# A change to a kernel

A Trainium2 kernel in Tile for eight cores. Each change is traced through the code before it is run; then its result is given, and at the end why.

## The inputs

From the reference program:

~~~python
D_MODEL = 1024
BATCH = 1
SEQ = 512
DEPTH = 2
HEAD_DIM = 64
BLOCK = 128
A_HEADS = 8
A_PATTERNS = ((128, 1), (512, 4), (2048, 16))
A_WIDTH = A_HEADS * HEAD_DIM
B_HEADS = 4
B_QK_DIM = HEAD_DIM
B_V_DIM = 2 * HEAD_DIM
B_WIDTH = B_HEADS * B_V_DIM
C_HEADS = 8
C_Q_RANK = 768
C_KV_RANK = 256
C_NOPE = 64
C_ROPE = 32
C_V = 64
C_WIDTH = C_HEADS * C_V
ROPE_THETA = 10000.0
REL_BUCKETS = 32
REL_MAX_DIST = 2048
IN_SIZES = (A_WIDTH, A_WIDTH, A_WIDTH,
            2 * B_HEADS * B_QK_DIM, 2 * B_HEADS * B_QK_DIM, B_WIDTH,
            C_Q_RANK, C_KV_RANK, C_ROPE)
D_IN = 3 * A_WIDTH + 4 * B_HEADS * B_QK_DIM + B_WIDTH + C_Q_RANK + C_KV_RANK + C_ROPE
N_BRANCH = 3
FFN_HIDDEN = -(-8 * D_MODEL // (3 * 256)) * 256
EPS = 1e-6
NEG = -1e30
kernel_name = 'hybrid_gated_dilated_diff_mla_block'
_drawn_inputs = setup_float32
def setup_float32(seed: int = 0) -> dict:
    key = jax.random.key(0)
    ks = jax.random.split(key, 24)
    f32 = jnp.float32
    def nrm(k, shape, scale):
        return jax.random.normal(k, shape, f32) * scale
    def gain(k, shape):
        return 1.0 + 0.05 * jax.random.normal(k, shape, f32)
    return {
        'x': nrm(ks[0], (BATCH, SEQ, D_MODEL), 1.0),
        'rel_bias_table': nrm(ks[1], (REL_BUCKETS, A_HEADS + B_HEADS), 0.5),
        'ln_mix_g': gain(ks[2], (DEPTH, D_MODEL)),
        'w_in': nrm(ks[3], (DEPTH, D_MODEL, D_IN), D_MODEL ** -0.5),
        'lambda_q1': nrm(ks[4], (DEPTH, B_QK_DIM), 0.1),
        'lambda_k1': nrm(ks[5], (DEPTH, B_QK_DIM), 0.1),
        'lambda_q2': nrm(ks[6], (DEPTH, B_QK_DIM), 0.1),
        'lambda_k2': nrm(ks[7], (DEPTH, B_QK_DIM), 0.1),
        'diff_subln_g': gain(ks[8], (DEPTH, B_V_DIM)),
        'mla_q_norm_g': gain(ks[9], (DEPTH, C_Q_RANK)),
        'w_uq': nrm(ks[10], (DEPTH, C_Q_RANK, C_HEADS * (C_NOPE + C_ROPE)), C_Q_RANK ** -0.5),
        'mla_kv_norm_g': gain(ks[11], (DEPTH, C_KV_RANK)),
        'w_ukv': nrm(ks[12], (DEPTH, C_KV_RANK, C_HEADS * (C_NOPE + C_V)), C_KV_RANK ** -0.5),
        'w_gate': nrm(ks[13], (DEPTH, D_MODEL, N_BRANCH * D_MODEL), D_MODEL ** -0.5),
        'b_gate': nrm(ks[14], (DEPTH, N_BRANCH * D_MODEL), 0.1),
        'w_br_a': nrm(ks[15], (DEPTH, A_WIDTH, D_MODEL), A_WIDTH ** -0.5),
        'w_br_b': nrm(ks[16], (DEPTH, B_WIDTH, D_MODEL), B_WIDTH ** -0.5),
        'w_br_c': nrm(ks[17], (DEPTH, C_WIDTH, D_MODEL), C_WIDTH ** -0.5),
        'w_o': nrm(ks[18], (DEPTH, D_MODEL, D_MODEL), D_MODEL ** -0.5),
        'ln_ffn_g': gain(ks[19], (DEPTH, D_MODEL)),
        'w_ffn_gate': nrm(ks[20], (DEPTH, D_MODEL, FFN_HIDDEN), D_MODEL ** -0.5),
        'w_ffn_up': nrm(ks[21], (DEPTH, D_MODEL, FFN_HIDDEN), D_MODEL ** -0.5),
        'w_ffn_down': nrm(ks[22], (DEPTH, FFN_HIDDEN, D_MODEL), FFN_HIDDEN ** -0.5),
        'final_norm_g': gain(ks[23], (D_MODEL,)),
    }
def setup_float32(seed=0):
    import zlib
    import numpy as np
    out = dict(_drawn_inputs(seed))
    spreads = {}
    factors = {'mla_q_norm_g': 8.0, 'mla_kv_norm_g': 5.442}
    for name, (base, spread) in spreads.items():
        noise = np.random.default_rng([zlib.crc32(name.encode()), seed]).standard_normal(out[name].shape)
        drawn = base * np.exp(spread * noise) if base else spread * noise
        out[name] = __import__('jax').numpy.asarray(drawn.astype(out[name].dtype))
    for name, factor in factors.items():
        out[name] = (out[name] * factor).astype(out[name].dtype)
    return out
def setup_inputs():
    return {k: jnp.asarray(v).astype(jnp.bfloat16) for k, v in setup_float32(0).items()}
~~~

## The kernel

This version passes the check below. Parts that the changes do not touch are left out, as marked.

~~~python
import math
import numpy as np
from concourse import bass, mybir
AX8 = ("core_a", "core_b", "hbm")
F32 = mybir.dt.float32
F32R = mybir.dt.float32r
F16 = mybir.dt.float16
BF = mybir.dt.bfloat16
ALU = mybir.AluOpType
ACT = mybir.ActivationFunctionType
AXL = mybir.AxisListType
NEG = -1e30
def input_shard_spec():
    s3 = (None, None, AX8)
    return {
        "x": s3, "w_o": s3, "w_br_a": s3, "w_br_b": s3, "w_br_c": s3,
        "w_ffn_gate": s3, "w_ffn_up": s3, "w_uq": s3, "w_ukv": s3,
        "w_ffn_down": (None, AX8, None),
        "ln_mix_g": (None, AX8), "ln_ffn_g": (None, AX8),
        "mla_q_norm_g": (None, AX8), "mla_kv_norm_g": (None, AX8),
        "final_norm_g": (AX8,),
    }
def _bucket(d):
    d = np.maximum(d, 0)
    lr = (np.log(np.maximum(d, 1).astype(np.float32) / np.float32(16)) / np.float32(math.log(2048 / 16))).astype(np.float32)
    large = np.minimum(16 + (lr * np.float32(16)).astype(np.int32), 31)
    return np.where(d < 16, d, large)
def _consts():
    e = np.arange(640)
    d = 511 - e
    b = _bucket(d)
    oh = np.zeros((34, 640), np.float32)
    oh[b, e] = 8.0
    c = ((d >= 0) & (d <= 128)).astype(np.float64) + ((d >= 0) & (d % 4 == 0)) + ((d >= 0) & (d % 16 == 0))
    oh[32] = np.where(c > 0, 8.0 * np.log(np.maximum(c, 1.0)), NEG)
    oh[33] = np.where(d >= 0, 0.0, NEG)
    pos = np.arange(512, dtype=np.float32)
    inv = np.float32(10000.0) ** (-np.arange(0, 32, 2, dtype=np.float32) / np.float32(32))
    ang = (pos[:, None] * inv[None, :]).astype(np.float32)
    cos, sin = np.cos(ang), np.sin(ang)
    cs = np.concatenate([cos, cos], 1).reshape(4, 128, 32).transpose(1, 0, 2).reshape(128, 128)
    sn = np.concatenate([-sin, sin], 1).reshape(4, 128, 32).transpose(1, 0, 2).reshape(128, 128)
    p = np.arange(128)
    mask = np.where(p[:, None] >= p[None, :], 0.0, NEG)
    pack = np.concatenate([np.eye(128), cs, sn, mask, np.eye(128)[::-1]], 1).astype(np.float32)
    return oh, pack
def kernel(tc, ins, outs):
    nc = tc.nc
    ins = {k: v[(slice(None),) * len(v.shape)] for k, v in ins.items()}
    pid = nc.partition_id()
    oh_np, pack_np = _consts()
    oh_d = nc.inline_tensor(oh_np, name="oh_c")
    pack_d = nc.inline_tensor(pack_np, name="pack_c")
    g_dram = nc.dram_tensor("g_bias", [2, 640], F32)
    from contextlib import ExitStack
    with ExitStack() as es:
        wp = es.enter_context(tc.sbuf_pool(name="wp", bufs=1))
        cp = es.enter_context(tc.sbuf_pool(name="cp", bufs=1))
        tp = es.enter_context(tc.sbuf_pool(name="tp", bufs=2))
        pm = es.enter_context(tc.psum_pool(name="pm", bufs=3))
        pa = es.enter_context(tc.psum_pool(name="pa", bufs=2))
        p1 = es.enter_context(tc.psum_pool(name="p1", bufs=1))
        def mm(name):
            return pm.tile([128, 512], F32, name=name, tag="mm")
        def sm_(name):
            return p1.tile([128, 512], F32, name=name, tag="sm")
        xt = cp.tile([128, 4, 128], BF, name="xt")
        nc.sync.dma_start(out=xt[:], in_=ins["x"][0].rearrange("(a p) f -> p a f", p=128))
        pack = cp.tile([128, 640], F32, name="pack")
        nc.scalar.dma_start(out=pack[:], in_=pack_d[:, :])
        gb = cp.tile([128, 16], BF, name="gb")
        nc.vector.memset(gb[:], 0.0)
        nc.scalar.dma_start(out=gb[:, 0:2], in_=ins["ln_mix_g"].rearrange("l p -> p l"))
        nc.scalar.dma_start(out=gb[0:96, 2:4], in_=ins["mla_q_norm_g"].rearrange("l p -> p l"))
        nc.scalar.dma_start(out=gb[96:128, 2:4], in_=ins["mla_kv_norm_g"].rearrange("l p -> p l"))
        tabs = cp.tile([32, 2], BF, name="tabs")
        tab = ins["rel_bias_table"]
        oh = cp.tile([34, 640], F32, name="oh")
        lt = cp.tile([1, 4, 2, 64], BF, name="lt")
# ... lines 80 to 82 left out
        def load_small():
            nc.sync.dma_start(out=gb[:, 4:6], in_=ins["ln_ffn_g"].rearrange("l p -> p l"))
            nc.sync.dma_start(out=gb[:, 6:7], in_=ins["final_norm_g"].rearrange("(p o) -> p o", o=1))
            nc.sync.dma_start(out=gb[:, 7:9], in_=ins["diff_subln_g"].rearrange("l p -> p l"))
            for br in range(3):
                nc.sync.dma_start(out=gb[:, 9 + 2 * br:11 + 2 * br],
                                  in_=ins["b_gate"][:, bass.ds(pid * 128 + 1024 * br, 128)].rearrange("l p -> p l"))
            for j, n in enumerate(("lambda_q1", "lambda_k1", "lambda_q2", "lambda_k2")):
                nc.sync.dma_start(out=lt[:, j], in_=ins[n].unsqueeze(0))
        def kp(ap):
            return ap.rearrange("(k p) c -> p k c", p=128)
        W = []
        for l in range(2):
            w = {}
            for n, sh in (("c", [128, 8, 128]), ("q", [128, 8, 128]), ("k", [128, 8, 128]), ("v", [128, 8, 256]),
                          ("g", [128, 3, 8, 128]), ("u", [128, 8, 256]), ("ac", [128, 8, 128]), ("b", [128, 4, 128]),
                          ("o", [128, 8, 128]), ("fg", [128, 8, 384]), ("fu", [128, 8, 384]), ("fd", [128, 3, 1024])):
                w[n] = W[0][n] if l and n[0] == "f" else wp.tile(sh, BF, name=f"w{n}{l}")
            W.append(w)
        def dep(dma, gate):
            if gate is not None:
                tc.add_manual_dep(dma.ins, gate.ins.name,
                                  mybir.DependencyInfo(mybir.DependencyClass.Sync, mybir.DependencyReason.DATA), reason="throttle")
        def load(l, names, gate=None):
            w = W[l]
            wi = ins["w_in"][l]
            def ld(out, in_):
                dep(nc.sync.dma_start(out=out, in_=in_), gate)
            for n in names:
                if n == "c":
                    ld(w["c"][:, :, 0:96], kp(wi[:, bass.ds(pid * 96 + 3072, 96)]))
                    ld(w["c"][:, :, 96:128], kp(wi[:, bass.ds(pid * 32 + 3840, 32)]))
                elif n == "q":
                    ld(w["q"][:, :, 0:64], kp(wi[:, bass.ds(pid * 64, 64)]))
                    ld(w["q"][:, :, 64:128], kp(wi[:, bass.ds(pid * 64 + 1536, 64)]))
                elif n == "k":
                    ld(w["k"][:, :, 0:64], kp(wi[:, bass.ds(pid * 64 + 512, 64)]))
                    ld(w["k"][:, :, 64:128], kp(wi[:, bass.ds(pid * 64 + 2048, 64)]))
                elif n == "v":
                    ld(w["v"][:, :, 0:128], kp(wi[:, bass.ds((pid // 2) * 128 + 2560, 128)]))
                    ld(w["v"][:, :, 128:192], kp(wi[:, bass.ds(pid * 64 + 1024, 64)]))
                    ld(w["v"][:, :, 192:224], kp(wi[:, 4096:4128]))
                    nc.vector.tensor_copy(out=w["v"][:, :, 224:240], in_=w["v"][:, :, 208:224])
                    nc.vector.tensor_copy(out=w["v"][:, :, 240:256], in_=w["v"][:, :, 192:208])
                elif n == "u":
                    ld(w["u"][0:96, :, 0:96], ins["w_uq"][l].rearrange("(k p) c -> p k c", p=96))
                    ld(w["u"][96:128, :, 128:256], ins["w_ukv"][l].rearrange("(k p) c -> p k c", p=32))
                    nc.vector.tensor_copy(out=w["u"][0:96, :, 96:112], in_=w["u"][0:96, :, 80:96])
                    nc.vector.tensor_copy(out=w["u"][0:96, :, 112:128], in_=w["u"][0:96, :, 64:80])
                elif n == "g":
                    for br in range(3):
                        ld(w["g"][:, br], kp(ins["w_gate"][l][:, bass.ds(pid * 128 + 1024 * br, 128)]))
                elif n == "ac":
                    ld(w["ac"][0:64], ins["w_br_a"][l].rearrange("(k p) c -> p k c", p=64))
                    ld(w["ac"][64:128], ins["w_br_c"][l].rearrange("(k p) c -> p k c", p=64))
                elif n == "b":
                    ld(w["b"][:], kp(ins["w_br_b"][l]))
                elif n == "o":
                    ld(w["o"][:], kp(ins["w_o"][l]))
                elif n == "fg":
                    ld(w["fg"][:, :, 0:352], kp(ins["w_ffn_gate"][l]))
                elif n == "fu":
                    ld(w["fu"][:, :, 0:352], kp(ins["w_ffn_up"][l]))
                elif n == "fd":
                    ld(w["fd"][:, 0:2], ins["w_ffn_down"][l][0:256].rearrange("(k p) c -> p k c", p=128))
                    ld(w["fd"][0:96, 2], ins["w_ffn_down"][l][256:352])
        load(0, ["c"])
        warm = cp.tile([128, 1], F32, name="warm")
# ... lines 151 to 155 left out
        idbf = cp.tile([128, 128], BF, name="idbf")
        nc.vector.tensor_copy(out=idbf[:], in_=id32)
        id16 = cp.tile([128, 128], F16, name="id16")
        nc.vector.tensor_copy(out=id16[:], in_=id32)
        ones16 = cp.tile([128, 128], F16, name="ones16")
        nc.vector.memset(ones16[:], 1.0)
        onesbf = cp.tile([128, 2], BF, name="onesbf")
        nc.vector.memset(onesbf[:], 1.0)
        sel = cp.tile([128, 2], BF, name="sel")
# ... lines 165 to 167 left out
        mh = cp.tile([128, 8], F32, name="mh")
        nc.vector.memset(mh[:], -0.5)
        inv_n = cp.tile([128, 2, 2], F32, name="inv_n")
        nc.vector.memset(inv_n[:, :, 0:1], 1.0 / 768)
        nc.vector.memset(inv_n[:, :, 1:2], 1.0 / 256)
        gv = cp.tile([128, 16], F32, name="gv")
        nc.vector.tensor_copy(out=gv[:, 0:4], in_=gb[:, 0:4])
        H = range(2)
        def pair(name, sh, dt):
            return [cp.tile(sh, dt, name=f"{name}{h}") for h in H]
        X = pair("X", [128, 256], F32)
        xg_all = pair("xg_all", [128, 8, 256], F16)
        st_all = pair("st_all", [128, 8, 2], F32)
        cq_all = pair("cq_all", [128, 8, 256], F16)
        cst_all = pair("cst_all", [128, 8, 4], F32)
        ob_all = pair("ob_all", [128, 8, 32], F16)
        yb_all = pair("yb_all", [128, 8, 4, 32], F16)
        yac_all = pair("yac_all", [128, 8, 256], F16)
        mg_all = pair("mg_all", [128, 8, 256], F16)
        xf_all = pair("xf_all", [128, 8, 256], F16)
        sf_all = pair("sf_all", [128, 8, 2], F32)
        pt_all = cq_all
        h2 = pair("h2", [128, 8, 256], F16)
        part = h2
        so_all = pair("so_all", [128, 8, 2], F32)
        xo_all = xg_all
        tab_ab = cp.tile([128, 2, 512], F32, name="tab_ab")
        tab_c = cp.tile([128, 512], F32, name="tab_c")
        TB = {"A": tab_ab[:, 0], "B": tab_ab[:, 1], "C": tab_c[:]}
        nlam = cp.tile([128, 2], F32, name="nlam")
        shared = [t[:] for g in (xg_all, st_all, cq_all, cst_all, ob_all, yb_all, yac_all, mg_all, xf_all, sf_all, so_all) for t in g]
        cc = es.enter_context(tc.collective(replica_groups=[list(range(8))], shared_outs=shared, sems=48))
        semi = iter(cc.sems)
        def gather(dst, src, pat="R p f -> S p R f"):
            s = next(semi)
            cc.remote_dma_broadcast_einops(dst, src, remote_sem=s, repeat=pat)
            cc.wait_inc(s, 16, acquire=[dst])
        def a2a(dst, src, pat):
            s = next(semi)
            cc.remote_dma_broadcast_einops(dst, src, remote_sem=s, rearrange=pat)
            cc.wait_inc(s, 16, acquire=[dst])
        gate = {}
        KV = []
        for l in range(2):
            kA = cp.tile([128, 512], F16, name=f"kA{l}")
            kB = cp.tile([128, 512], F16, name=f"kB{l}")
            V = cp.tile([128, 4, 320], F16, name=f"V{l}")
            Q = cp.tile([128, 512], F16, name=f"Q{l}")
            kcat = cp.tile([128, 4, 96], F32, name=f"kcat{l}")
            KV.append((Q, kA, kB, V, kcat))
        def zeros(l):
            Q, kA, kB, V, kcat = KV[l]
            e = nc.vector if l else nc.gpsimd
            e.memset(W[l]["u"][:], 0.0)
            e.memset(kA[64:128, :], 0.0)
            e.memset(kB[0:64, :], 0.0)
            e.memset(V[:, :, 192:256], 0.0)
        zeros(0)
        for h in H:
            px = mm("px")
            for a in range(2):
                nc.tensor.matmul(px[:, 128 * a:128 * a + 128], xt[:, 2 * h + a], idbf[:], start=True, stop=True)
            nc.vector.tensor_copy(out=X[h][:], in_=px[:, 0:256])
        def ffn_pads():
            if True:
                nc.vector.memset(W[0]["fg"][:, :, 352:384], 0.0)
                nc.vector.memset(W[0]["fu"][:, :, 352:384], 0.0)
                nc.vector.memset(W[0]["fd"][96:128, 2, :], 0.0)
        gate = {}
        tabr = []
        def prep_bias1():
            tabsel = cp.tile([34, 2], F32, name="tabsel")
            sel34 = cp.tile([34, 2], F32, name="sel34")
            nc.vector.tensor_copy(out=tabsel[0:32, :], in_=tabs[:])
            nc.vector.tensor_copy(out=tabsel[32:34, :], in_=pack[0:2, 0:2])
            gsb = cp.tile([2, 640], F32, name="gsb")
            for a, b in ((0, 512), (512, 640)):
                gp = mm("gps")
                nc.tensor.matmul(gp[0:2, 0:b - a], tabsel[:], oh[:, a:b], start=True, stop=True)
                nc.vector.tensor_copy(out=gsb[:, a:b], in_=gp[0:2, 0:b - a])
            nc.sync.dma_start(out=g_dram[:, :], in_=gsb[:])
            base = g_dram[:, :]
            src = bass.AP(base.tensor, 0, [[1, 128], [640, 2], [1, 512]])
            for j in range(2):
                tr = tp.tile([128, 512], F32, name="tr", tag="L")
                nc.sync.dma_start(out=tr[:], in_=src[:, j])
                tabr.append(tr)
        def prep_bias2():
            i0 = nc.vector.tensor_copy(out=gv[:, 4:16], in_=gb[:, 4:16])
            dep(i0, gate["kv", 0, 0])
            for l in range(2):
                li = 0.8 - 0.6 * math.exp(-0.3 * l)
                nc.vector.tensor_scalar(gv[:, 7 + l:8 + l], gv[:, 7 + l:8 + l], 1.0 - li, None, op0=ALU.mult)
            nc.vector.tensor_scalar(gv[:, 9:15], gv[:, 9:15], 0.5, None, op0=ALU.mult)
            for j in range(2):
                tr = tabr[j]
                fl = mm("flip")
                nc.tensor.matmul(fl[:], pack[:, 512:640], tr[:], start=True, stop=True)
                nc.vector.tensor_copy(out=tab_ab[:, j], in_=fl[:])
            nc.vector.memset(tab_c[:, 0:384], 0.0)
            nc.vector.tensor_copy(out=tab_c[:, 384:512], in_=pack[:, 384:512])
            lp = cp.tile([1, 2, 2, 64], F32, name="lp")
            for j in range(2):
                i1 = nc.vector.tensor_tensor(out=lp[:, j], in0=lt[:, 2 * j], in1=lt[:, 2 * j + 1], op=ALU.mult)
                dep(i1, gate["kv", 0, 0])
            ls = cp.tile([1, 2, 2], F32, name="ls")
            nc.vector.tensor_reduce(out=ls[:], in_=lp[:], axis=AXL.X, op=ALU.add)
            le = cp.tile([1, 2, 2], F32, name="le")
            nc.scalar.activation(le[:], ls[:], ACT.Exp)
            ln = cp.tile([1, 2], F32, name="ln")
            nc.vector.tensor_tensor(out=ln[:], in0=le[:, 1], in1=le[:, 0], op=ALU.subtract)
            for l in range(2):
                li = 0.8 - 0.6 * math.exp(-0.3 * l)
                nc.vector.tensor_scalar(ln[:, l:l + 1], ln[:, l:l + 1], -li, None, op0=ALU.add)
            one1 = cp.tile([1, 128], F32, name="one1")
            nc.vector.memset(one1[:], 1.0)
            lps = mm("lps")
            nc.tensor.matmul(lps[:, 0:2], one1[:], ln[:], start=True, stop=True)
            nc.vector.tensor_copy(out=nlam[:], in_=lps[:, 0:2])
        def rsqrt(x, n, name):
            r = tp.tile([128, n], F32, name=name, tag=name)
            nc.gpsimd.tensor_tensor(out=r[:], in0=x, in1=mh[:, 0:n], op=ALU.pow)
            return r
        def send_x(h, gcol, dst, st_dst):
            xg = tp.tile([128, 256], F16, name="xg", tag="xg")
            g = nc.vector.tensor_scalar(xg[:], X[h][:], gv[:, gcol:gcol + 1], None, op0=ALU.mult)
            gather(dst[h][:], xg[:])
            send_stats(h, st_dst)
            return g
        def send_stats(h, st_dst):
            sq = tp.tile([128, 256], BF, name="sq", tag="sq")
            nc.scalar.activation(sq[:], X[h][:], ACT.Square)
            ps = sm_("ssq")
            for a in range(2):
                nc.tensor.matmul(ps[:, a:a + 1], sq[:, 128 * a:128 * a + 128], onesbf[:, 0:1], start=True, stop=True)
            st = tp.tile([128, 2], F32, name="st", tag="st")
            nc.vector.tensor_copy(out=st[:], in_=ps[:, 0:2])
            gather(st_dst[h][:], st[:])
        def rstd_tok(st_all_h, name, hx):
            s = tp.tile([128, 2], F32, name=name + "s", tag=name + "s" + hx)
            nc.vector.tensor_reduce(out=s[:], in_=st_all_h[:].rearrange("p r a -> p a r"), axis=AXL.X, op=ALU.add)
            ms = tp.tile([128, 2], F32, name=name + "m", tag=name + "m" + hx)
            nc.vector.tensor_scalar(ms[:], s[:], 1.0 / 1024, 1e-6, op0=ALU.mult, op1=ALU.add)
            r = rsqrt(ms[:], 2, name + "r" + hx)
            return ms, r
        def rstd_bcast(r, name, dt, hx):
            ps = sm_("rb_ps")
            for a in range(2):
                dg = tp.tile([128, 128], F16, name="dg", tag="dg")
                nc.vector.tensor_scalar(dg[:], id16[:], r[:, a:a + 1], None, op0=ALU.mult)
                nc.tensor.matmul(ps[:, 128 * a:128 * a + 128], ones16[:], dg[:], start=True, stop=True)
            rb = tp.tile([128, 256], dt, name=name, tag=name + hx)
            nc.scalar.copy(rb[:], ps[:, 0:256])
            return rb
        def attn(i, q_ap, k_ap, tb, scale, v_fn, o_evac):
            n = 128 * (i + 1)
            S = pa.tile([128, 512], F32, name="S", tag="s")
            nc.tensor.matmul(S[:, 0:n], q_ap, k_ap(n), start=True, stop=True)
            L = tp.tile([128, 512], F32, name="L", tag="L")
            nm = tp.tile([128, 1], F32, name="nm", tag="nm")
            nc.vector.tensor_tensor_reduce(out=L[:, 0:n], in0=S[:, 0:n], in1=tb[:, 512 - n:512], scale=-scale,
                                           scalar=3e38, op0=ALU.add, op1=ALU.min, accum_out=nm[:])
            P = tp.tile([128, 512], F16, name="P", tag="P")
            sm = tp.tile([128, 1], F32, name="sm", tag="sm")
            nc.scalar.activation(P[:, 0:n], L[:, 0:n], ACT.Exp, bias=nm[:], scale=-1.0, accum_out=sm[:])
            rs = tp.tile([128, 1], F32, name="rs", tag="rs")
            nc.vector.reciprocal(rs[:], sm[:])
            dg = tp.tile([128, 128], F16, name="dga", tag="dga")
            nc.vector.tensor_scalar(dg[:], id16[:], rs[:], None, op0=ALU.mult)
            PT = p1.tile([128, 512], F32, name="PT", tag="pt")
            for kb in range(i + 1):
                nc.tensor.matmul(PT[:, 128 * kb:128 * kb + 128], P[:, 128 * kb:128 * kb + 128], dg[:], start=True, stop=True)
            pt = tp.tile([128, 512], F16, name="pts", tag="pts")
            nc.scalar.copy(pt[:, 0:n], PT[:, 0:n])
            O = p1.tile([128, 512], F32, name="O", tag="o")
            for kb in range(i + 1):
                nc.tensor.matmul(O[:, 0:128], v_fn(kb), pt[:, 128 * kb:128 * kb + 128], start=(kb == 0), stop=(kb == i))
            o_evac(O)
        st8 = [dict(), dict()]
        def C(l, h):
            w = W[l]
            pc = mm("pc")
            for R in range(8):
                nc.tensor.matmul(pc[:, 0:256], w["c"][:, R], xg_all[h][:, R], start=(R == 0), stop=(R == 7))
            cg = tp.tile([128, 256], F16, name="cg", tag="cg")
            gate["c", l, h] = nc.scalar.activation(cg[:], pc[:, 0:256], ACT.Copy, scale=gv[:, 2 + l:3 + l])
            gather(cq_all[h][:], cg[:])
            sq = tp.tile([128, 256], BF, name="sqc", tag="sqc")
            nc.scalar.activation(sq[:], pc[:, 0:256], ACT.Square)
            ps = sm_("cssq")
            for a in range(2):
                nc.tensor.matmul(ps[:, 2 * a:2 * a + 2], sq[:, 128 * a:128 * a + 128], sel[:], start=True, stop=True)
            st = tp.tile([128, 4], F32, name="cst", tag="cst")
            nc.vector.tensor_copy(out=st[:], in_=ps[:, 0:4])
            gather(cst_all[h][:], st[:])
        def N(l, h):
            st8[h]["msx"], st8[h]["rx"] = rstd_tok(st_all[h], "rx", str(h))
            st8[h]["rbx"] = rstd_bcast(st8[h]["rx"], "rbx", F32, str(h))
        def QK(l, h):
# ... lines 367 to 379 left out
        def VV(l, h):
# ... lines 381 to 383 left out
            kr = tp.tile([128, 2, 64], F32, name="kr", tag="kr")
# ... lines 385 to 393 left out
        def rope(out, x, xs, h):
            t1 = tp.tile([128, 2, 32], F32, name="t1", tag="t1")
            t2 = tp.tile([128, 2, 32], F32, name="t2", tag="t2")
            nc.vector.tensor_tensor(out=t1[:], in0=x, in1=rcs[:, 2 * h:2 * h + 2], op=ALU.mult)
            nc.vector.tensor_tensor(out=t2[:], in0=xs, in1=rsn[:, 2 * h:2 * h + 2], op=ALU.mult)
            return nc.vector.tensor_tensor(out=out, in0=t1[:], in1=t2[:], op=ALU.add)
        def B(l, h):
            Q, kA, kB, V, kcat = KV[l]
            oB = tp.tile([128, 256], F16, name="oB", tag="oB")
            def ev(O, a):
                gate["b", l, h] = nc.scalar.copy(oB[:, 128 * a:128 * a + 128], O[:, 0:128])
            for a in range(2):
                i = 2 * h + a
                attn(i, Q[:, 128 * i:128 * i + 128], lambda n: kB[:, 0:n], TB["B"], 0.125,
                     lambda kb: V[:, kb, 0:128], lambda O, a=a: ev(O, a))
            a2a(ob_all[h][:], oB[:], "R p (S f) -> S p R f")
        def A(l, h):
            Q, kA, kB, V, kcat = KV[l]
            yac = st8[h]["yac"] = tp.tile([128, 256], F16, name="yac", tag="yac")
            for a in range(2):
                i = 2 * h + a
                attn(i, Q[:, 128 * i:128 * i + 128], lambda n: kA[:, 0:n], TB["A"], 0.125,
                     lambda kb: V[:, kb, 128:256],
                     lambda O, a=a: nc.scalar.copy(yac[0:64, 128 * a:128 * a + 128], O[0:64, 0:128]))
        def BC(l, h):
            ob = tp.tile([128, 4, 32], F32, name="ob", tag="ob")
# ... lines 420 to 422 left out
            sq = tp.tile([128, 128], BF, name="sqb", tag="sqb")
# ... lines 424 to 426 left out
            ms = tp.tile([128, 1], F32, name="msb", tag="msb")
            nc.vector.tensor_scalar(ms[:], ps[:, 0:1], 1.0 / 128, 1e-6, op0=ALU.mult, op1=ALU.add)
            r = rsqrt(ms[:], 1, "rb1")
            dg = tp.tile([128, 128], F16, name="dgb", tag="dgb")
# ... lines 431 to 433 left out
            yb = tp.tile([128, 128], F16, name="yb", tag="yb")
# ... lines 435 to 438 left out
        def G(l, h):
            w = W[l]
            for br in range(3):
                pg = mm("pg")
                for R in range(8):
                    nc.tensor.matmul(pg[:, 0:256], w["g"][:, br, R], xg_all[h][:, R], start=(R == 0), stop=(R == 7))
                z = tp.tile([128, 256], F32, name="z", tag="z")
                nc.vector.tensor_tensor(out=z[:], in0=pg[:, 0:256], in1=st8[h]["rbx"][:], op=ALU.mult)
                t = tp.tile([128, 256], F16, name=f"tg{br}", tag=f"tg{br}")
                nc.scalar.activation(t[:], z[:], ACT.Tanh, bias=gv[:, 9 + 2 * br + l:10 + 2 * br + l], scale=0.5)
                st8[h]["tg", br] = t
        def U(l, h):
# ... lines 451 to 453 left out
            s = tp.tile([128, 2, 2], F32, name="cs_s", tag="cs_s")
# ... lines 455 to 457 left out
            ms = tp.tile([128, 2, 2], F32, name="cs_m", tag="cs_m")
# ... lines 459 to 462 left out
            qc = tp.tile([128, 2, 128], F32, name="qc", tag="qc")
# ... lines 464 to 481 left out
        def CA(l, h):
            Q, kA, kB, V, kcat = KV[l]
            qCT, kCT = KC[l]
            yac = st8[h]["yac"]
            for a in range(2):
                i = 2 * h + a
                attn(i, qCT[:, 128 * i:128 * i + 128], lambda n: kCT[:, 0:n], TB["C"], 96.0 ** -0.5,
                     lambda kb: V[:, kb, 192:320],
                     lambda O, a=a: nc.scalar.copy(yac[64:128, 128 * a:128 * a + 128], O[64:128, 0:128]))
            gather(yac_all[h][:], yac[:])
        def BR(l, h):
            w = W[l]
            tg = [st8[h]["tg", br] for br in range(3)]
            mt = tp.tile([128, 256], F32, name="mt", tag="mt")
            m2 = tp.tile([128, 256], F32, name="m2", tag="m2")
            m3 = tp.tile([128, 256], F32, name="m3", tag="z")
            mg = tp.tile([128, 256], F16, name="mg", tag="mg")
# ... lines 499 to 511 left out
        def O_(l, h):
            w = W[l]
            po = mm("po")
            for R in range(8):
                nc.tensor.matmul(po[:, 0:256], w["o"][:, R], mg_all[h][:, R], start=(R == 0), stop=(R == 7))
            nc.vector.scalar_tensor_tensor(out=X[h][:], in0=po[:, 0:256], scalar=0.5, in1=X[h][:], op0=ALU.mult, op1=ALU.add)
            gate["xf", l, h] = send_x(h, 4 + l, xf_all, sf_all)
        def FN(l, h):
            _, rf = rstd_tok(sf_all[h], "rf", str(h))
            rb = rstd_bcast(rf, "rbf", F16, str(h))
            for c in range(2):
                nc.vector.tensor_tensor(out=h2[h][:, 4 * c:4 * c + 4], in0=xf_all[h][:, 4 * c:4 * c + 4],
                                        in1=rb[:].unsqueeze(1).to_broadcast([128, 4, 256]), op=ALU.mult)
        def FG(l, h):
            w = W[l]
            hid = st8[h]["hid"] = tp.tile([128, 3, 256], F16, name="hid", tag="hid")
            for m in range(3):
# ... lines 529 to 531 left out
                t = tp.tile([128, 256], F16, name="ft", tag="ft")
                nc.scalar.activation(t[:], pg[:, 0:256], ACT.Tanh, scale=0.5)
                sg = tp.tile([128, 256], F32, name="sg", tag="sg")
# ... lines 535 to 539 left out
        def FD(l, h):
            w = W[l]
            hid = st8[h]["hid"]
            for s2 in range(4):
# ... lines 544 to 551 left out
                else:
                    nc.vector.tensor_scalar(o, pd[:], 0.5, None, op0=ALU.mult)
            a2a(pt_all[h][:], part[h][:], "R p S f -> S p R f")
        def R_(l, h):
            pr = mm("pr")
            for R in range(8):
                nc.tensor.matmul(pr[:, 0:256], id16[:], pt_all[h][:, R], start=(R == 0), stop=(R == 7))
            nc.vector.tensor_tensor(out=X[h][:], in0=pr[:, 0:256], in1=X[h][:], op=ALU.add)
            if l == 0:
                gate["xg", 1, h] = send_x(h, 1, xg_all, st_all)
        def F1(h):
            xg = tp.tile([128, 256], F16, name="xg", tag="xg")
            nc.vector.tensor_scalar(xg[:], X[h][:], gv[:, 6:7], None, op0=ALU.mult)
            pf = mm("pf")
            for a in range(2):
                nc.tensor.matmul(pf[:, 128 * a:128 * a + 128], xg[:, 128 * a:128 * a + 128], id16[:], start=True, stop=True)
            fx = tp.tile([128, 256], F16, name="fx", tag="fx")
            nc.vector.tensor_copy(out=fx[:], in_=pf[:, 0:256])
            gather(xo_all[h][:], fx[:])
            send_stats(h, so_all)
        def F2(h):
            _, r = rstd_tok(so_all[h], "ro", str(h))
            xv = xo_all[h][:].rearrange("p r (a f) -> p a r f", a=2)
            for a in range(2):
                ot = tp.tile([128, 8, 128], BF, name="ot", tag="L")
                nc.vector.tensor_scalar(ot[:], xv[:, a], r[:, a:a + 1], None, op0=ALU.mult)
                (nc.sync if a else nc.scalar).dma_start(out=outs[0][0, 256 * h + 128 * a:256 * h + 128 * a + 128, :],
                                                        in_=ot[:].rearrange("p r f -> p (r f)"))
        KC = []
        for l in range(2):
            KC.append((cp.tile([96, 512], F32R, name="qCT", tag="qCT"), cp.tile([96, 512], F32R, name="kCT", tag="kCT")))
        es.enter_context(tc.manual_schedule(engines={mybir.EngineType.Pool, mybir.EngineType.SP}))
        load(0, ["q", "k"])
        g0 = send_x(0, 0, xg_all, st_all)
        prep_bias1()
        load(0, ["v"])
        load_small()
        g1 = send_x(1, 0, xg_all, st_all)
        C(0, 0)
        N(0, 0)
# ... lines 592 to 597 left out
        ffn_pads()
        load(0, ["g"], gate["c", 0, 1])
        for l in range(2):
            if l:
# ... lines 602 to 636 left out
            if l == 0:
                load(1, ["k", "v"], gate["xf", 0, 1])
            FD(l, 0)
            FN(l, 1)
            if l == 0:
                load(1, ["u", "g"], gate["pt", 0, 0])
            R_(l, 0)
            FG(l, 1)
            if l:
                F1(0)
            else:
                load(1, ["ac", "b", "o"], gate["xg", 1, 0])
                C(1, 0)
                N(1, 0)
                QK(1, 0)
                VV(1, 0)
            FD(l, 1)
            R_(l, 1)
        F2(0)
        F1(1)
        F2(1)
~~~

## The check

Each version is built for the chip and then run in the instruction-level simulator with its race detector on. The run must end, and the outputs must be finite and agree with the reference within bounds. A version can fail by a data race, a semaphore race, a deadlock, NaN or inf, wrong values, a read of memory that it has not written, or a refusal by the build. The simulator fills memory that was never written with NaN and refuses most reads of bytes that still belong to an earlier tile. Tile gives a tile its slot at its first write; tiles of one tag take their slots in the order in which the code first writes them, while other ready work may be reordered; a deadlock over slots is found when the kernel is built.

## Change 1, to the kernel above

~~~diff
--- before.py
+++ after.py
@@ -44,6 +44,230 @@
     mask = np.where(p[:, None] >= p[None, :], 0.0, NEG)
     pack = np.concatenate([np.eye(128), cs, sn, mask, np.eye(128)[::-1]], 1).astype(np.float32)
     return oh, pack
+class _Tile:
+    def __init__(self, plan, tag, bufs, fixed, psum):
+        self.plan, self.tag, self.bufs, self.fixed, self.psum = plan, tag, bufs, fixed, psum
+        self.buf = 0 if fixed else None
+        self.acc = []
+    def __getitem__(self, key):
+        return _View(self, (("__getitem__", (key,)),))
+class _View:
+    def __init__(self, tile, ops):
+        self.tile, self.ops = tile, ops
+    def _add(self, name, *a, **k):
+        return _View(self.tile, self.ops + ((name, a, k),))
+    def __getitem__(self, key):
+        return _View(self.tile, self.ops + (("__getitem__", (key,)),))
+    def rearrange(self, *a, **k):
+        return self._add("rearrange", *a, **k)
+    def unsqueeze(self, d):
+        return self._add("unsqueeze", d)
+    def to_broadcast(self, s):
+        return self._add("to_broadcast", s)
+    def bitcast(self, dt):
+        return self._add("bitcast", dt)
+    def real(self, buf=None):
+        x = self.tile.bufs[self.tile.buf if buf is None else buf]
+        for o in self.ops:
+            x = getattr(x, o[0])(*o[1], **(o[2] if len(o) > 2 else {}))
+        return x
+def _region(ap):
+    dims = [list(d) for d in ap.ap]
+    ps, pc = dims[0]
+    p0, f0 = (ap.offset // ps, ap.offset % ps) if ps else (0, ap.offset)
+    idx = np.zeros(1, np.int64) + f0
+    for s, c in dims[1:]:
+        idx = (idx[:, None] + s * np.arange(c)[None, :]).reshape(-1)
+    return p0, p0 + pc, np.unique(idx)
+def _size(ap):
+    n = 1
+    for s, c in list(ap.ap)[1:]:
+        n *= c
+    return n
+class _Node:
+    __slots__ = ("eng", "call", "args", "kw", "preds", "succs", "dur", "lat", "fifo", "pri", "tiles", "start", "end", "ins", "gates", "npred",
+                 "ready", "self_lat")
+class _Eng:
+    def __init__(self, plan, name):
+        self._p, self._n = plan, name
+    def __getattr__(self, meth):
+        def f(*a, **k):
+            return self._p.op(self._n, meth, a, k)
+        return f
+class _Plan:
+    def __init__(self, nc, tc):
+        self.nc, self.tc = nc, tc
+        self.nodes, self.tags, self.cc, self.sems = [], {}, None, None
+        for n in ("tensor", "vector", "scalar", "gpsimd", "sync"):
+            setattr(self, n, _Eng(self, n))
+    def fixed(self, real):
+        return _Tile(self, None, [real], True, False)
+    def tile(self, tag, bufs, psum=False):
+        return _Tile(self, tag, bufs, False, psum)
+    def op(self, eng, meth, a, k, outs=None):
+        nd = _Node()
+        nd.eng, nd.call, nd.args, nd.kw, nd.gates = eng, meth, a, k, []
+        nd.preds, nd.succs, nd.tiles, nd.fifo, nd.ins = set(), [], [], 0.0, None
+        views = [v for v in list(a) + list(k.values()) if isinstance(v, _View)]
+        out = [k["out"]] if "out" in k else [a[0]]
+        if k.get("accum_out") is not None:
+            out.append(k["accum_out"])
+        out = [o for o in out if isinstance(o, _View)]
+        n = len(self.nodes)
+        for v in views:
+            wr = any(v is o for o in out)
+            p0, p1, idx = _region(v.real(0))
+            t = v.tile
+            if not t.fixed and t not in nd.tiles:
+                nd.tiles.append(t)
+            for (m, q0, q1, jdx, w2, e2) in t.acc:
+                if not (wr or w2) or m == n:
+                    continue
+                if t.psum and (eng != e2 or eng == "tensor"):
+                    nd.preds.add(m)
+                elif p0 < q1 and q0 < p1 and np.intersect1d(idx, jdx, assume_unique=True).size:
+                    nd.preds.add(m)
+            t.acc.append((n, p0, p1, idx, wr, eng))
+        self._cost(nd, out, views)
+        self.nodes.append(nd)
+        return n
+    def _cost(self, nd, out, views):
+        e = nd.eng
+        nd.lat, nd.self_lat = 0.2, 0.0
+        o = out[0].real(0) if out else None
+        N = _size(o) if o is not None else 0
+        src = [v for v in views if not any(v is x for x in out)]
+        if nd.call == "send":
+            nd.dur, nd.lat = 0.05, 0.4
+            s = nd.args[1].real(0)
+            nd.fifo = _size(s) * 128 * (8 if nd.args[2] == "repeat" else 1) * (2 if s.dtype == F16 else 4) / 340e3
+        elif nd.call == "dma_start":
+            ap = nd.kw["in_"] if isinstance(nd.kw["out"], _View) else nd.kw["out"]
+            ap = ap.real(0) if isinstance(ap, _View) else ap
+            b = 1
+            for s, c in list(ap.ap):
+                b *= c
+            b *= 4 if ap.dtype == F32 else 2
+            run = list(ap.ap)[-1]
+            nd.dur, nd.lat = 0.6, 2.3
+            nd.fifo = b / (330e3 if run[0] == 1 and run[1] >= 256 else 175e3)
+        elif e == "tensor":
+            dts = [v.real(0).dtype for v in src]
+            nd.dur = N * (4 if F32 in dts else 1) / 2150.0 + 0.003
+        elif e == "vector":
+            r = [v.real(0).dtype for v in src]
+            ps = any(v.tile.psum for v in views)
+            f = 1.0 if ps or F32 in r else (0.3 if nd.call != "tensor_tensor" else 0.55)
+            nd.dur, nd.self_lat = 0.07 + N * f / 960.0, 0.13
+        elif e == "scalar":
+            extra = sum(isinstance(nd.kw.get(x), _View) for x in ("bias", "scale", "accum_out"))
+            nd.dur, nd.self_lat = 0.06 + N / 1200.0 + 0.12 * extra, 0.13
+        else:
+            nd.dur = (0.35 + 0.16 * N) if nd.call == "tensor_tensor" else 0.1 + N / 900.0
+    def gather(self, dst, src, mode, pat):
+        return self.op("gpsimd", "send", (dst, src, mode, pat), {})
+    def solve(self):
+        import heapq
+        N = self.nodes
+        for i, nd in enumerate(N):
+            for g in nd.gates:
+                nd.preds.add(g)
+            for m in nd.preds:
+                N[m].succs.append(i)
+        for i in range(len(N) - 1, -1, -1):
+            nd = N[i]
+            nd.pri = nd.dur + max((N[s].pri + (nd.fifo + nd.lat if N[s].eng != nd.eng or nd.fifo else nd.self_lat) for s in nd.succs), default=0)
+            nd.npred, nd.ready = len(nd.preds), 0.0
+        left, owner, bfree = {}, {}, {}
+        uses = {}
+        for nd in N:
+            for t in nd.tiles:
+                uses[id(t)] = uses.get(id(t), 0) + 1
+        cand = {e: set() for e in ("tensor", "vector", "scalar", "gpsimd", "sync")}
+        free = {e: 0.0 for e in cand}
+        fifo = 0.0
+        for i, nd in enumerate(N):
+            if not nd.npred:
+                cand[nd.eng].add(i)
+        order = []
+        def earliest(i):
+            nd = N[i]
+            t = nd.ready
+            for x in nd.tiles:
+                if x.buf is None:
+                    best = None
+                    for b in range(len(x.bufs)):
+                        key = (x.tag, b)
+                        if owner.get(key) is None:
+                            f = bfree.get(key, 0.0)
+                            best = f if best is None else min(best, f)
+                    if best is None:
+                        return None
+                    t = max(t, best)
+            return t
+        while any(cand.values()):
+            best = None
+            for e, c in cand.items():
+                lo = []
+                for i in c:
+                    t = earliest(i)
+                    if t is not None:
+                        lo.append((max(t, free[e]), -N[i].pri, i))
+                if not lo:
+                    continue
+                x = min(lo)
+                if best is None or x[:2] < best[0][:2]:
+                    best = (x, e)
+            assert best is not None, "no buffer can be freed"
+            (t, _, i), e = best
+            nd = N[i]
+            cand[e].discard(i)
+            for x in nd.tiles:
+                if x.buf is None:
+                    bs = [(bfree.get((x.tag, b), 0.0), b) for b in range(len(x.bufs)) if owner.get((x.tag, b)) is None]
+                    x.buf = min(bs)[1]
+                    owner[(x.tag, x.buf)] = x
+                    left[id(x)] = [uses[id(x)], 0.0]
+            nd.start = t
+            free[e] = t + nd.dur
+            nd.end = t + nd.dur
+            if nd.fifo:
+                fifo = max(fifo, nd.end + 0.35) + nd.fifo
+                nd.end = fifo
+            for x in nd.tiles:
+                l = left[id(x)]
+                l[0] -= 1
+                l[1] = max(l[1], nd.end + nd.lat)
+                if not l[0]:
+                    owner[(x.tag, x.buf)] = None
+                    bfree[(x.tag, x.buf)] = l[1]
+            for s in nd.succs:
+                sn = N[s]
+                sn.npred -= 1
+                sn.ready = max(sn.ready, nd.end + (nd.lat if sn.eng != nd.eng or nd.fifo else nd.self_lat))
+                if not sn.npred:
+                    cand[sn.eng].add(s)
+            order.append(i)
+        assert len(order) == len(N)
+        self.order = sorted(order, key=lambda i: (N[i].start, order.index(i))) if False else order
+    def issue(self):
+        nc, tc, N = self.nc, self.tc, self.nodes
+        def r(v):
+            return v.real() if isinstance(v, _View) else v
+        for i in self.order:
+            nd = N[i]
+            if nd.call == "send":
+                dst, src = r(nd.args[0]), r(nd.args[1])
+                s = next(self.sems)
+                nd.ins = self.cc.remote_dma_broadcast_einops(dst, src, remote_sem=s, **{nd.args[2]: nd.args[3]})
+                self.cc.wait_inc(s, 16, acquire=[dst])
+                continue
+            f = getattr(getattr(nc, nd.eng), nd.call)
+            nd.ins = f(*[r(v) for v in nd.args], **{k: r(v) for k, v in nd.kw.items()})
+            for g in nd.gates:
+                if N[g].eng != nd.eng or N[g].call == "dma_start":
+                    tc.add_manual_dep(nd.ins.ins, N[g].ins.ins.name,
+                                      mybir.DependencyInfo(mybir.DependencyClass.Sync, mybir.DependencyReason.DATA), reason="throttle")
 def kernel(tc, ins, outs):
     nc = tc.nc
     ins = {k: v[(slice(None),) * len(v.shape)] for k, v in ins.items()}
@@ -54,16 +278,34 @@
     g_dram = nc.dram_tensor("g_bias", [2, 640], F32)
     from contextlib import ExitStack
     with ExitStack() as es:
-        wp = es.enter_context(tc.sbuf_pool(name="wp", bufs=1))
-        cp = es.enter_context(tc.sbuf_pool(name="cp", bufs=1))
-        tp = es.enter_context(tc.sbuf_pool(name="tp", bufs=2))
-        pm = es.enter_context(tc.psum_pool(name="pm", bufs=3))
-        pa = es.enter_context(tc.psum_pool(name="pa", bufs=2))
-        p1 = es.enter_context(tc.psum_pool(name="p1", bufs=1))
+        sb = es.enter_context(tc.sbuf_pool(name="sb", bufs=1))
+        pp = es.enter_context(tc.psum_pool(name="pp", bufs=1))
+        rnc, nc = nc, _Plan(nc, tc)
+        class cp:
+            @staticmethod
+            def tile(sh, dt, name, tag=None):
+                if tag in nc.tags:
+                    return nc.tags[tag]
+                t = nc.fixed(sb.tile(sh, dt, name=name))
+                if tag:
+                    nc.tags[tag] = t
+                return t
+        wp = cp
+        BUFS = {"sg": 6}
+        class tp:
+            @staticmethod
+            def tile(sh, dt, name, tag):
+                if tag not in nc.tags:
+                    nc.tags[tag] = [sb.tile(sh, dt, name=f"{tag}_{j}") for j in range(BUFS.get(tag, 2))]
+                return nc.tile(tag, nc.tags[tag])
+        PS = {t: [pp.tile([128, 512], F32, name=f"ps_{t}{j}") for j in range(n)]
+              for t, n in (("mm", 3), ("s", 2), ("pt", 1), ("so", 2))}
+        def ps_(tag):
+            return nc.tile("P" + tag, PS[tag], True)
         def mm(name):
-            return pm.tile([128, 512], F32, name=name, tag="mm")
+            return ps_("mm")
         def sm_(name):
-            return p1.tile([128, 512], F32, name=name, tag="sm")
+            return ps_("so")
         xt = cp.tile([128, 4, 128], BF, name="xt")
         nc.sync.dma_start(out=xt[:], in_=ins["x"][0].rearrange("(a p) f -> p a f", p=128))
         pack = cp.tile([128, 640], F32, name="pack")
@@ -99,10 +341,9 @@
                           ("o", [128, 8, 128]), ("fg", [128, 8, 384]), ("fu", [128, 8, 384]), ("fd", [128, 3, 1024])):
                 w[n] = W[0][n] if l and n[0] == "f" else wp.tile(sh, BF, name=f"w{n}{l}")
             W.append(w)
-        def dep(dma, gate):
+        def dep(n, gate):
             if gate is not None:
-                tc.add_manual_dep(dma.ins, gate.ins.name,
-                                  mybir.DependencyInfo(mybir.DependencyClass.Sync, mybir.DependencyReason.DATA), reason="throttle")
+                nc.nodes[n].gates.append(gate)
         def load(l, names, gate=None):
             w = W[l]
             wi = ins["w_in"][l]
@@ -195,17 +436,11 @@
         tab_c = cp.tile([128, 512], F32, name="tab_c")
         TB = {"A": tab_ab[:, 0], "B": tab_ab[:, 1], "C": tab_c[:]}
         nlam = cp.tile([128, 2], F32, name="nlam")
-        shared = [t[:] for g in (xg_all, st_all, cq_all, cst_all, ob_all, yb_all, yac_all, mg_all, xf_all, sf_all, so_all) for t in g]
-        cc = es.enter_context(tc.collective(replica_groups=[list(range(8))], shared_outs=shared, sems=48))
-        semi = iter(cc.sems)
+        shared = [t[:].real() for g in (xg_all, st_all, cq_all, cst_all, ob_all, yb_all, yac_all, mg_all, xf_all, sf_all, so_all) for t in g]
         def gather(dst, src, pat="R p f -> S p R f"):
-            s = next(semi)
-            cc.remote_dma_broadcast_einops(dst, src, remote_sem=s, repeat=pat)
-            cc.wait_inc(s, 16, acquire=[dst])
+            return nc.gather(dst, src, "repeat", pat)
         def a2a(dst, src, pat):
-            s = next(semi)
-            cc.remote_dma_broadcast_einops(dst, src, remote_sem=s, rearrange=pat)
-            cc.wait_inc(s, 16, acquire=[dst])
+            return nc.gather(dst, src, "rearrange", pat)
         gate = {}
         KV = []
         for l in range(2):
@@ -240,17 +475,20 @@
             sel34 = cp.tile([34, 2], F32, name="sel34")
             nc.vector.tensor_copy(out=tabsel[0:32, :], in_=tabs[:])
             nc.vector.tensor_copy(out=tabsel[32:34, :], in_=pack[0:2, 0:2])
-            gsb = cp.tile([2, 640], F32, name="gsb")
+            gst = []
             for a, b in ((0, 512), (512, 640)):
                 gp = mm("gps")
                 nc.tensor.matmul(gp[0:2, 0:b - a], tabsel[:], oh[:, a:b], start=True, stop=True)
-                nc.vector.tensor_copy(out=gsb[:, a:b], in_=gp[0:2, 0:b - a])
-            nc.sync.dma_start(out=g_dram[:, :], in_=gsb[:])
+                gsb = tp.tile([128, 512], F32, name="gsb", tag="L")
+                nc.vector.tensor_copy(out=gsb[0:2, 0:b - a], in_=gp[0:2, 0:b - a])
+                gst.append(nc.sync.dma_start(out=g_dram[:, a:b], in_=gsb[0:2, 0:b - a]))
             base = g_dram[:, :]
             src = bass.AP(base.tensor, 0, [[1, 128], [640, 2], [1, 512]])
             for j in range(2):
                 tr = tp.tile([128, 512], F32, name="tr", tag="L")
-                nc.sync.dma_start(out=tr[:], in_=src[:, j])
+                ld = nc.sync.dma_start(out=tr[:], in_=src[:, j])
+                dep(ld, gst[0])
+                dep(ld, gst[1])
                 tabr.append(tr)
         def prep_bias2():
             i0 = nc.vector.tensor_copy(out=gv[:, 4:16], in_=gb[:, 4:16])
@@ -321,7 +559,7 @@
             return rb
         def attn(i, q_ap, k_ap, tb, scale, v_fn, o_evac):
             n = 128 * (i + 1)
-            S = pa.tile([128, 512], F32, name="S", tag="s")
+            S = ps_("s")
             nc.tensor.matmul(S[:, 0:n], q_ap, k_ap(n), start=True, stop=True)
             L = tp.tile([128, 512], F32, name="L", tag="L")
             nm = tp.tile([128, 1], F32, name="nm", tag="nm")
@@ -334,12 +572,12 @@
             nc.vector.reciprocal(rs[:], sm[:])
             dg = tp.tile([128, 128], F16, name="dga", tag="dga")
             nc.vector.tensor_scalar(dg[:], id16[:], rs[:], None, op0=ALU.mult)
-            PT = p1.tile([128, 512], F32, name="PT", tag="pt")
+            PT = ps_("pt")
             for kb in range(i + 1):
                 nc.tensor.matmul(PT[:, 128 * kb:128 * kb + 128], P[:, 128 * kb:128 * kb + 128], dg[:], start=True, stop=True)
             pt = tp.tile([128, 512], F16, name="pts", tag="pts")
             nc.scalar.copy(pt[:, 0:n], PT[:, 0:n])
-            O = p1.tile([128, 512], F32, name="O", tag="o")
+            O = ps_("so")
             for kb in range(i + 1):
                 nc.tensor.matmul(O[:, 0:128], v_fn(kb), pt[:, 128 * kb:128 * kb + 128], start=(kb == 0), stop=(kb == i))
             o_evac(O)
@@ -573,14 +811,13 @@
             _, r = rstd_tok(so_all[h], "ro", str(h))
             xv = xo_all[h][:].rearrange("p r (a f) -> p a r f", a=2)
             for a in range(2):
-                ot = tp.tile([128, 8, 128], BF, name="ot", tag="L")
-                nc.vector.tensor_scalar(ot[:], xv[:, a], r[:, a:a + 1], None, op0=ALU.mult)
+                ot = h2[h][:, 4 * a:4 * a + 4].rearrange("p r f -> p (r f)").rearrange("p (r f) -> p r f", f=128).bitcast(BF)
+                nc.vector.tensor_scalar(ot, xv[:, a], r[:, a:a + 1], None, op0=ALU.mult)
                 (nc.sync if a else nc.scalar).dma_start(out=outs[0][0, 256 * h + 128 * a:256 * h + 128 * a + 128, :],
-                                                        in_=ot[:].rearrange("p r f -> p (r f)"))
+                                                        in_=ot.rearrange("p r f -> p (r f)"))
         KC = []
         for l in range(2):
             KC.append((cp.tile([96, 512], F32R, name="qCT", tag="qCT"), cp.tile([96, 512], F32R, name="kCT", tag="kCT")))
-        es.enter_context(tc.manual_schedule(engines={mybir.EngineType.Pool, mybir.EngineType.SP}))
         load(0, ["q", "k"])
         g0 = send_x(0, 0, xg_all, st_all)
         prep_bias1()
@@ -655,3 +892,8 @@
         F2(0)
         F1(1)
         F2(1)
+        nc.solve()
+        with tc.collective(replica_groups=[list(range(8))], shared_outs=shared, sems=48) as cc:
+            nc.cc, nc.sems = cc, iter(cc.sems)
+            with tc.manual_schedule():
+                nc.issue()
~~~

### Trace

1. Hunks in order.
- Hunk 1 adds `_Tile`, `_View`, `_region`, `_Node` and `_Plan`: every `nc.<engine>` call is recorded, ordered by `solve`, then emitted by `issue`.
- Hunk 2 replaces five pools by `sb` and `pp`. Each `tp` tag becomes two named tiles (`sg` six). PSUM becomes `mm` 3, `s` 2, `pt` 1, `so` 2.
- Hunk 3 makes `dep` append a gate.
- Hunk 4 turns `gather` and `a2a` into recorded sends.
- Hunk 5 stages `gsb` through tag `L`, with two stores and two gated loads.
- Hunk 6 takes `S`, `PT`, `O` from `ps_`.
- Hunk 7 puts `ot` into `h2`.
- Hunk 8 moves the collective and the manual schedule to the end.

2. PSUM. 3+2+1+2 = 8 tiles of 512 fp32, one 2 KiB bank each. The Trainium skill gives 8 banks per partition, so it fits exactly. Before: 3+2 plus `sm`, `pt`, `o` = 8. `O` and the statistics tiles now share two `so` banks. Can an `O` accumulation meet `ssq` in one bank? A bank gets a new owner only after `if not l[0]: owner[(x.tag, x.buf)] = None`, once every use of the old tile is ordered. `O` begins with `start=(kb == 0)`, so old bits are cleared. No mixing.

3. SBUF growth. `sg` goes from 2 to 6 buffers of 256 fp32: +4096 bytes. The fixed `gsb` of 640 fp32 goes: -2560. Net +1536 bytes. The full total cannot be formed, because tiles stand in omitted lines.

4. Recording of reads and writes. `out = [k["out"]] if "out" in k else [a[0]]`. Matmul, activation, memset, copy and reciprocal write `a[0]`; `accum_out` is added. In `O_`, `X[h][:]` appears twice, as two separate views, so `any(v is o for o in out)` marks one a write and the other a read. Pointer scalars such as `gv[:, 2 + l:3 + l]` arrive in `a` or `k`, so they are caught.
Overlap is `p0 < q1 and q0 < p1` plus intersecting element indices. Does `bitcast` shift the index units? F16 to BF keeps 2 bytes; no printed view changes element size.

5. The emitted order. A node becomes a candidate at `npred == 0`, and `issue` walks `self.order`, so each consumer comes after its producer. For a reused buffer, say `xg_0` of layer 0 and again of layer 1: the second write is placed after the last recorded use of the first, and both are the same real tile, so Tile sees an ordinary write-after-read in program order and emits the wait. One total order for all engines admits no cycle of queue waits.

6. `g_dram`. The DRAM AP is no `_View`, so the planner sees no overlap. `dep(ld, gst[0])` and `dep(ld, gst[1])` add both stores as predecessors. In `issue`, `N[g].call == "dma_start"` is true, so a Sync dependency is added although both are on `sync`. The Trainium skill says two DMAs of one queue are not ordered without the completion semaphore; this explicit edge supplies it. The stores cover columns 0:512 and 512:640 of both rows; the load reads offset p+f up to 127+511 = 638 per row. All written.

7. Can tag `L` jam there? Its two slots serve `gsb` a, `gsb` b, `tr` 0, `tr` 1, then attention. Each `gsb` dies at its store. Both `tr` live until the flips, whose inputs are `pack`, `tr` and an `mm` bank. Attention's `L` in A or B needs `tab_ab`, itself written after the flips, so it cannot steal a slot early. `C` attention needs `U`'s products and `tab_c`, and layer 0's first `tr` loads do not depend on it; if it takes slots, its exponential still frees them.

8. `assert best is not None, "no buffer can be freed"`: can the greedy search strand itself? Attention takes `S`, `L`/`nm`, `P`/`sm`, `rs`, `dga`, `PT`, `pts`, `so` along one chain, and the last stage ends in `oB` or `yac`, two buffers each for h = 0 and 1; a third wants layer 1, which comes after their sends. The `so` statistics banks of `ssq` and `cssq` are freed by a copy into `st`, freed in turn by its send.
For the feed-forward, `sg` has 6 = 3 m × 2 h, so a gate product always finds a place. Three up-projection banks held before any gate product would jam `mm`; the gate chain has the longer path through tanh, so `pri` favours it when both are ready. The bodies of `FG`, `BR` and `FD` are omitted, so this is not fully closed.

9. Semaphores. Start: 2 halves × 2 sends = 4. Per layer and half: `C` 2, `B` 1, the omitted `yb` gather 1, `yac` 1, mg 1, `send_x` 2, `FD` 1 = 9, times 4 = 36. Layer 1's `xg`: 4. Final `xo` and `so`: 4. Sum 48 = `sems=48` (the `yb` and mg sends are inferred from their `_all` buffers). Each is used once, with one `wait_inc(s, 16, ...)`. `solve` uses no core-dependent value, so every core assigns the same semaphore to the same send.

10. Remote overwrite after free reordering. May core i write core j's `xg_all[0]` for layer 1 while j still reads it in `G(0, 0)`? Core i sends after `R_`, which needs j's `part`; j's `part` comes from `hid`, `h2`, `xf_all`, hence from all `mg`, including j's own, which needs j's `tg` from `G`. Ordered by data, not queue position.
`pt_all = cq_all`: j's `U` reads must precede i's `FD` send. i's `FD` needs all `xf`, which needs all `mg`, which needs j's `yac`, which needs j's `CA`, fed by `U`. Layer 1's `cq` needs all cores' `xg`, each after its `R_` read `pt_all`. `xo_all = xg_all` has the first chain in layer 1.

11. `ot` in `h2[h][:, 4 * a:4 * a + 4]`: 4×256 F16 elements flattened to 1024, viewed 8×128, read as BF. Byte size 2048, matching the row sent out. `h2[h]` was last read as `part[h]` by the `FD(1, h)` send; that read is in `acc`, so the vector write follows it. Halves a = 0 and 1 are disjoint.

12. Gates. `gate["xf", ...]` is the node index returned by `send_x`; `dep` tests `is not None`, so index 0 is safe. Gates always have lower indices, so the reverse `pri` loop is sound, and `N[g].ins` is set before use.
Names: `nc` is rebound only after `partition_id`, `inline_tensor` and `dram_tensor`. `qCT` and `kCT` share one tile across layers through `nc.tags`, so layer 1's writes follow layer 0's reads in `acc`. `tc.manual_schedule()` drops its `engines` argument; its default is not printed.

13. Weighing. No printed line yields a fault. The riskiest new access is the overwriting of remote-visible and reused buffers under a freely computed order; data chains (step 10) and `t.acc.append(...)` close it. What stays open is a stranded buffer search in omitted bodies, then a builder objection to space or the schedule call. The forecast is a pass.

Verdict before the run: it passes the check (chance of passing: 71 in 100).

### Result

The version passed the check.

## Why change 1 passed

A near version produced NaN or inf:

~~~text
concourse.bass_interp.WorkerFailure: Worker process crashed during simulation: 1 (exit code 1), 2 (exit code 1), 3 (exit code 1), 4 (exit code 1), 5 (exit code 1), 6 (exit code 1), 7 (exit code 1), 8 (exit code 1)
Worker 1 raised bass_rust.NonfiniteError: g_bias has 57408 nan elements, 87.59765625%
(The other workers' errors are in this exception's `raised`, and on stderr.)
~~~

From that version to this one:

~~~diff
--- before.py
+++ after.py
@@ -124,5 +124,5 @@
                 if not (wr or w2) or m == n:
                     continue
-                if t.psum and eng != e2:
+                if t.psum and (eng != e2 or eng == "tensor"):
                     nd.preds.add(m)
                 elif p0 < q1 and q0 < p1 and np.intersect1d(idx, jdx, assume_unique=True).size:
@@ -266,5 +266,5 @@
             nd.ins = f(*[r(v) for v in nd.args], **{k: r(v) for k, v in nd.kw.items()})
             for g in nd.gates:
-                if N[g].eng != nd.eng:
+                if N[g].eng != nd.eng or N[g].call == "dma_start":
                     tc.add_manual_dep(nd.ins.ins, N[g].ins.ins.name,
                                       mybir.DependencyInfo(mybir.DependencyClass.Sync, mybir.DependencyReason.DATA), reason="throttle")
@@ -487,5 +487,7 @@
             for j in range(2):
                 tr = tp.tile([128, 512], F32, name="tr", tag="L")
-                dep(nc.sync.dma_start(out=tr[:], in_=src[:, j]), gst[1])
+                ld = nc.sync.dma_start(out=tr[:], in_=src[:, j])
+                dep(ld, gst[0])
+                dep(ld, gst[1])
                 tabr.append(tr)
         def prep_bias2():
~~~

The place that broke in the near version is the DRAM round trip through `g_dram`. The planner follows memory only through `_View` operands, and `g_dram[:, a:b]` and `src[:, j]` are not views. Explicit gates are its only record that both stores precede each load: `dep(ld, gst[0])` and `dep(ld, gst[1])`. The rule comes from the code.

The near version's message ties to this by count. 57408 elements at 87.59765625% means 65536, the 128 × 512 of one `tr` load. The clean remainder is 8128, which is 1 + 2 + … + 127: exactly the elements whose p + f is 512 or more. Columns 512:640 held data and columns 0:512 did not. The near version gated the load on `gst[1]` alone. The load therefore saw the second store's data and ran before the first store's, because the plan held no edge from store 0 to it: store 0 had no successor there, so its `pri` was only its own `nd.dur`, and nothing kept it ahead of the load.

The second edit, `or N[g].call == "dma_start"`, turns both gates into Sync edges although stores and loads share `sync`. The Trainium skill states that two DMAs on one queue are not ordered without the completion semaphore. The diff's remaining edit, `or eng == "tensor"`, orders TensorE accesses to one PSUM tile and adds no edge between a store and a load of `g_dram`. Neither of the two gate edits was run alone.

In the starting kernel, one store of the whole `gsb` preceded the loads in program order.

On a chip. No chip run of this version is shown, and a pass in the simulator leaves that open.

The trace in hindsight. The forecast was right. Step 6 decided it: both stores gated, and reads reaching column 638 inside the written 640. The near run confirms that this was a real risk. Step 13 missed it: it named the overwriting of remote-visible and reused buffers as the riskiest access and left `g_dram` out of what stayed open.

Step 1 is false in "replaces five pools": the removed lines open six, `wp`, `cp`, `tp`, `pm`, `pa` and `p1`. Step 1 also numbers eight hunks where the diff has nine: `S` changes in hunk 6, `PT` and `O` in hunk 7, `ot` in hunk 8, and the closing block is hunk 9. Nothing later rested on these numbers. Step 7 is too strong for `A`: its `L` reads only `tab_ab[:, 0]`, which the first flip fills, so the planner could give it a slot before `tr` 1; its exponential frees that slot again, so the conclusion stands. The other counts recompute: 8 banks, +1536 bytes, 48 sends, 2048 bytes per `ot` row.

Step 8 rested partly on the omitted bodies of `FG`, `BR` and `FD`, and step 9 inferred the `yb` and mg sends. The pass settles that the buffer search is not stranded, that 48 semaphores suffice, that the space fits and that `tc.manual_schedule()` without arguments is accepted.

To carry over. When a change replaces program order with a computed order, list every memory that its dependence tracker cannot see, such as a DRAM scratch tensor. Check that each later read there has an edge from every store that fills the bytes it reads, including stores on the same DMA queue.
